# A change to a kernel

A Trainium2 kernel in raw Bass. Each change is traced through the code before it is run; then its result is given, and at the end why.

## The inputs

From the reference program:

~~~python
D_MODEL = 1024
BATCH = 1
SEQ = 256
DEPTH = 2
GRID_W = 64
CTX_LEN = 256
N_HEADS = 8
N_KV_HEADS = 2
HEAD_DIM = 64
GROUP = N_HEADS // N_KV_HEADS
WINDOW = 128
BLOCK = 128
ROPE_BASE = 10000.0
ROPE_FREQS = HEAD_DIM // 4
CONF_W = 256
CONF_K = 31
SC_W = 256
SC_K = 3
FN_W = 256
FN_GROUPS = 4
FN_GROUP_W = FN_W // FN_GROUPS
N_BRANCH = 4
Q_W = N_HEADS * HEAD_DIM
KV_W = N_KV_HEADS * HEAD_DIM
IN_SIZES = (Q_W, KV_W, KV_W, 2 * CONF_W, SC_W, SC_W, SC_W, FN_W, N_BRANCH * D_MODEL)
IN_W = Q_W + 2 * KV_W + 2 * CONF_W + 3 * SC_W + FN_W + N_BRANCH * D_MODEL
D_FF = 2816
FFN_K = 3
EPS = 1e-6
NEG_INF = -1e30
kernel_name = "hybrid_parallel_mixer_dit_block"
_drawn_inputs = setup_inputs
def setup_inputs(seed: int = 0) -> dict:
    key = jax.random.key(seed)
    ks = jax.random.split(key, 25)
    D = D_MODEL
    def nrm(k, shape, s):
        return jax.random.normal(k, shape, jnp.float32) * s
    return {
        "x": nrm(ks[0], (BATCH, SEQ, D), 1.0),
        "c": nrm(ks[1], (BATCH, D), 1.0),
        "ctx": nrm(ks[2], (BATCH, CTX_LEN, D), 1.0),
        "c_ctx": nrm(ks[3], (D,), 1.0),
        "w_ada": nrm(ks[4], (DEPTH, D, 6 * D), 0.5 * D ** -0.5),
        "b_ada": nrm(ks[5], (DEPTH, 6 * D), 0.02),
        "g_mix": 1.0 + nrm(ks[6], (DEPTH, D), 0.02),
        "w_in": nrm(ks[7], (DEPTH, D, IN_W), D ** -0.5),
        "attn_sink": nrm(ks[8], (DEPTH, N_HEADS), 1.0),
        "conf_dw_w": nrm(ks[9], (DEPTH, CONF_K, CONF_W), CONF_K ** -0.5),
        "conf_dw_b": nrm(ks[10], (DEPTH, CONF_W), 0.02),
        "conf_ln_g": 1.0 + nrm(ks[11], (DEPTH, CONF_W), 0.02),
        "conf_ln_b": nrm(ks[12], (DEPTH, CONF_W), 0.02),
        "sc_w": nrm(ks[13], (DEPTH, SC_K, SC_W), SC_K ** -0.5),
        "w_br_attn": nrm(ks[14], (DEPTH, Q_W, D), Q_W ** -0.5),
        "w_br_conf": nrm(ks[15], (DEPTH, CONF_W, D), CONF_W ** -0.5),
        "w_br_sconv": nrm(ks[16], (DEPTH, SC_W, D), SC_W ** -0.5),
        "w_br_fourier": nrm(ks[17], (DEPTH, FN_W, D), FN_W ** -0.5),
        "w_out": nrm(ks[18], (DEPTH, D, D), D ** -0.5),
        "g_ffn": 1.0 + nrm(ks[19], (DEPTH, D), 0.02),
        "w_up": nrm(ks[20], (DEPTH, D, 2 * D_FF), D ** -0.5),
        "ffn_dw_w": nrm(ks[21], (DEPTH, FFN_K, D_FF), FFN_K ** -0.5),
        "ffn_dw_b": nrm(ks[22], (DEPTH, D_FF), 0.02),
        "w_down": nrm(ks[23], (DEPTH, D_FF, D), D_FF ** -0.5),
        "g_final": 1.0 + nrm(ks[24], (D,), 0.02),
    }
def setup_inputs(seed=0):
    import zlib
    import numpy as np
    out = dict(_drawn_inputs(seed))
    spreads = {}
    factors = {'ctx': 3.307,
     'g_mix': 4.827,
     'attn_sink': 8.0,
     'conf_dw_b': 64.0,
     'conf_ln_g': 200.0,
     'conf_ln_b': 200.0,
     'g_ffn': 20.199,
     'ffn_dw_b': 29.533,
     'g_final': 23.077}
    for name, (base, spread) in spreads.items():
        noise = np.random.default_rng([zlib.crc32(name.encode()), seed]).standard_normal(out[name].shape)
        drawn = base * np.exp(spread * noise) if base else spread * noise
        out[name] = __import__('jax').numpy.asarray(drawn.astype(out[name].dtype))
    for name, factor in factors.items():
        out[name] = (out[name] * factor).astype(out[name].dtype)
    return out
~~~

## The kernel

This version passes the check below. Parts that the changes do not touch are left out, as marked.

~~~python
from contextlib import ExitStack
import concourse.bass as bass
from concourse import mybir
F32 = mybir.dt.float32
F32R = mybir.dt.float32r
BF16 = mybir.dt.bfloat16
ALU = mybir.AluOpType
ACT = mybir.ActivationFunctionType
AX = mybir.AxisListType
P = 128
D = 1024
DEPTH = 2
# ... lines 13 to 69 left out
for _name, _n in [("cc", 2 * KD), ("b_ada", DEPTH * ADA_L), ("g_mix", DEPTH * KD), ("g_ffn", DEPTH * KD),
                  ("g_final", KD), ("sink", DEPTH * N_HEADS), ("conf_w", DEPTH * TAPS), ("conf_b", DEPTH * 2),
                  ("ln_g", DEPTH * 2), ("ln_b", DEPTH * 2), ("sc_w", DEPTH * 2 * SC_K),
                  ("ffn_w", DEPTH * 2 * HALF_FF * 3), ("ffn_b", DEPTH * 2 * HALF_FF), ("eps", 1), ("one", 1)]:
# ... lines 74 to 79 left out
    MAT[_name] = _at
    _at += _n
NMAT = _at
def normed(r, s):
    return (2 * r if r < 4 else 7) + s + 1
class Step:
    def __init__(self, n, idx, i=None):
        self.n, self.idx, self.i = n, idx, i
        self.slot = n % SLOTS
    def up(self, base, per=4):
        return base if self.i is None else base + per * self.i
    def filled(self, item, ahead=0):
        p = PLACE[(item, self.n + ahead)]
        per = 0 if self.i is None else (PLACE[(item, self.n + ahead + SLOTS)] - p) * 16 // SLOTS
        return p % SLOTS, self.up(16 * (p // SLOTS + 1), per)
def walk(eng, layer, name, step, lead=0, skip=0, keep=0):
    first, count = layer * PER_LAYER + START[name], LEN[name]
    if lead:
        skip = max(skip, -(-lead // SLOTS))
    groups = (count - keep) // SLOTS
    if groups - skip < 2:
        skip = groups = 0
    for idx in range(lead, min(skip * SLOTS, count)):
        step(Step(first + idx, idx))
    if groups:
        with eng.Fori(skip, groups) as i:
            for j in range(SLOTS):
                step(Step(first + j, j, i))
        lead = 0
    for idx in range(max(lead, groups * SLOTS), count):
        step(Step(first + idx, idx))
def program(nc, io):
    ctx = ExitStack()
    with ctx:
        base = -(-nc.sbuf_base // 32) * 32
        top = [base]
        def at(name, shape, dt, offset):
            return nc.alloc_sbuf_tensor_at(name, [P] + shape, dt, offset=offset)
        def place(name, shape, dt=F32):
            size = 4
            for s in shape:
                size *= s
            offset = top[0]
            top[0] += -(-size // 32) * 32
            return at(name, shape, dt, offset)
        SLOT = HALF_FF * P
        raw = place("raw", [SLOTS, SLOT])
        w_hi = place("w_hi", [SLOTS, SLOT], F32R)
        w_lo = place("w_lo", [SLOTS, SLOT], F32R)
        sum_off = top[0]
        ada_sum = place("ada_sum", [2, KD * P])
        X = place("X", [KD, NT])
        h_off = top[0]
        h_hi = place("h_hi", [KD, NT], F32R)
        h_lo = place("h_lo", [KD, NT], F32R)
        y_off = top[0]
        y_hi = place("y_hi", [8, NT], F32R)
        y_lo = place("y_lo", [8, NT], F32R)
        yc_hi = place("yc_hi", [2, NT], F32R)
        yc_lo = place("yc_lo", [2, NT], F32R)
        top[0] = max(top[0], y_off + 4 * (16 * NT + 2 * NT + 2 * 2 * (SEQ + 2)))
        q_off = top[0]
        q = place("q", [4, NT])
        k_all = place("k", [NT])
        v = place("v", [NT // P, KV_W])
        glu = place("glu", [2, 2, SEQ + 2 * PAD])
        acc = place("acc", [2, NT])
        t_off = top[0]
        prob2 = place("prob", [2, NT])
        probT = place("probT", [2, NT])
        sqb = place("sqb", [NT])
        sqa = place("sqa", [NT])
        mat = place("mat", [NMAT])
        vec = place("vec", [NVEC])
        csil = place("csil", [KD, 2])
        csil_wide = at("csil_wide", [KD, 32], F32, t_off + 4 * NT * 2)
        mod = place("mod", [2, ADA_L, 2])
        gsc = place("gsc", [2, 2, KD])
        nsink = place("nsink", [DEPTH * N_HEADS])
        small = place("small", [2, 6, 2])
# ... lines 160 to 165 stand in the diff
        mg_lo = at("mg_lo", [KD, NT], F32R, y_off + 4 * KD * NT)
        assert y_off + 4 * NT * 2 * HALF_FF <= t_off
        hid_hi = at("hid_hi", [HALF_FF, NT], F32R, y_off)
        hid_lo = at("hid_lo", [HALF_FF, NT], F32R, y_off + 4 * HALF_FF * NT)
        x_in = at("x_in", [KD, NT], F32, q_off)
        ada_first = at("ada_first", [FIRST_SLOTS, KD, 2 * P], F32, y_off)
        assert y_off + 4 * FIRST_SLOTS * KD * 2 * P <= q_off + 4 * 5 * NT
        pc = at("pc", [2, NT], F32, y_off + 4 * 16 * NT)
        cx = at("cx", [2, 2, SEQ + 2], F32, y_off + 4 * 18 * NT)
        tmp = [at(f"tmp{b}", [NT], F32, t_off + 4 * NT * b) for b in range(2)]
        sig = [at(f"sig{b}", [NT], F32, t_off + 4 * NT * (2 + b)) for b in range(2)]
        qsig = [q[:, b, :] for b in range(2)]
        gtmp = [at(f"gtmp{b}", [NT], F32, sum_off + 4 * NT * b) for b in range(2)]
        gsig = [at(f"gsig{b}", [NT], F32, sum_off + 4 * NT * (2 + b)) for b in range(2)]
        assert 4 * NT * 4 <= 4 * 2 * KD * P
        y_out = at("y_out", [KD, SEQ], F32, h_off)
        psA = [ctx.enter_context(nc.psum_tensor(f"psA{b}", [P, 512], F32)) for b in range(4)]
        psB = [ctx.enter_context(nc.psum_tensor(f"psB{b}", [P, 512], F32)) for b in range(4)]
        def reduce_bank(n):
            if n < START["fn"]:
                return psB[0]
            return psB[n % 2 + (2 if START["cf"] <= n < START["out"] else 0)]
        spread_bank = [psB[3], psB[0]]
        out_bank = psB[2]
        def gate_bank(layer, n):
            return psA[2 * layer + n % 2]
        def mix_bank(layer, n):
            return psB[1] if layer and n % 2 else psB[3]
        def turn_bank(layer, half):
            return psB[0 if layer else half]
        def score_bank(layer, half):
            return psA[2 - 2 * layer + half]
        def pair_bank(layer, group, half):
            return psA[(2 * layer + 2 * group) % 4 + half]
        def sem(name):
            return ctx.enter_context(nc.semaphore(name))
        raw_full = [sem(f"raw_full{s}") for s in range(SLOTS)]
        first_in = [sem(f"first_in{c}") for c in range(KD)]
        first_mm, first_row, first_turn, first_mod, wide_zero = map(sem, (
            "first_mm", "first_row", "first_turn", "first_mod", "wide_zero"))
        first_sq, first_sum = sem("first_sq"), sem("first_sum")
        mats_late = sem("mats_late")
        x_full = [sem(f"x_full{j}") for j in range(4)]
        mats_in, vecs_in, x_again, stored = map(sem, ("mats_in", "vecs_in", "x_again", "stored"))
        band_in, band_done, gated = map(sem, ("band_in", "band_done", "gated"))
        head_done, rest_done = sem("head_done"), sem("rest_done")
        chunk_done = sem("chunk_done")
        evac = sem("evac")
        ada_acc, reduced = sem("ada_acc"), sem("ada_reduced")
        folded, v_mm, v_done, inv_col, spread, sq_last, half_done, x_half = map(sem, (
            "folded", "v_mm", "v_done", "inv_col", "spread", "sq_last", "half_done", "x_half"))
        tap_pool = sem("tap_pool")
        csil_done, nsink_done, mod_done, gsc_done = map(sem, ("csil_done", "nsink_done", "mod_done", "gsc_done"))
        sq_done, sq_sum, stat, root, inv, ht, h_head, h_rest = map(sem, (
            "sq_done", "sq_sum", "stat", "root", "inv", "ht", "h_head", "h_rest"))
        pads, rot, rope, fc_mm, fc, fn_mm, fn_head, fn_rest = map(sem, (
            "pads", "rot", "rope", "fc_mm", "fc", "fn_mm", "fn_head", "fn_rest"))
        sc_step, sc_head, sc_rest, sigd = map(sem, ("sc_step", "sc_head", "sc_rest", "sigd"))
        s_mm, negm, expd, den, pn, t_mm, pt, o_mm, o_head, o_rest = map(sem, (
            "s_mm", "negm", "expd", "den", "pn", "t_mm", "pt", "o_mm", "o_head", "o_rest"))
        tap, ln_mean, ln_xc, ln_sq, ln_var, ln_root, ln_inv, ln_n, ln_silu, ln_head, ln_rest = map(sem, (
            "tap", "ln_mean", "ln_xc", "ln_sq", "ln_var", "ln_root", "ln_inv", "ln_n", "ln_silu", "ln_head",
            "ln_rest"))
        m_sum, m_head, m_rest = map(sem, ("m_sum", "m_head", "m_rest"))
        cv, silu, hid_head, hid_rest, fin = map(sem, ("cv", "silu", "hid_head", "hid_rest", "fin"))
        def M(name, n=128, off=0):
            return mat[:, MAT[name] + off:MAT[name] + off + n]
        def V(name, i):
            return vec[:, VEC[name] + i:VEC[name] + i + 1]
        def Vd(name, i):
            return vec[:, bass.ds(VEC[name] + i, 1)]
        def streams(layer):
            return 2 if layer == 0 else 1
        def norm_streams(r):
            return 2 if r < 3 else 1
        def both(ap, T):
            return ap.rearrange("p (s t) -> p s t", s=T // SEQ)
        def branch_sum(layer, o):
            return X[:, o, 0:NT] if layer == 0 else X[:, o, SEQ:NT]
        def f_in(layer, c):
# ... lines 246 to 256 left out
        def at_place(layer, place, late):
            count, every = NB[layer], 1 + layer
            k, odd = divmod(place - late, every)
            return k if odd == 0 and 0 <= k < count else None
# ... lines 261 to 271 left out
        def _(sp):
# ... lines 273 to 296 left out
            for layer in range(DEPTH):
                for name, _, tiles in PHASES:
                    src = io[f"w_{name}{layer}"]
                    def load(st):
# ... lines 301 to 303 left out
                        slot_free(p, 0 if st.i is None else SLOTS * st.i)
                        dst = raw[:, p % SLOTS, 0:tiles * P]
                        if st.i is None:
# ... lines 307 to 325 left out
        def _(pool):
# ... lines 327 to 330 left out
            for layer in range(DEPTH):
# ... lines 332 to 341 left out
                for c in range(2):
                    w = 3 * (2 * layer + c)
                    u = both(pc[:, c, 0:T], T)
                    for step in range(6):
# ... lines 346 to 350 left out
                        elif step in (0, 1, 3):
                            op = pool.tensor_scalar(part if step else u, cx[:, c, 0:S, tap3:tap3 + SEQ],
                                                    V("sc_w", w + tap3), 0.0, ALU.mult, ALU.add)
# ... lines 354 to 360 left out
                for j in range(CONF_K):
                    w = V("conf_w", TAPS * layer + CONF_K + j)
                    src = glu[:, 1, 0:S, j:j + SEQ]
                    if j == 0:
                        pool.tensor_scalar(dst, src, w, V("conf_b", 2 * layer + 1), ALU.mult, ALU.add)\
# ... lines 366 to 394 left out
        def _(pe):
# ... lines 396 to 435 left out
            def reduce_in_front(st):
                if st.i is None and st.n in REDUCE:
                    pe.wait_ge(evac, st.n - SLOTS + 1)
                    reduce_group(REDUCE[st.n], reduce_bank(st.n))
            def reduction_read(st, late=0):
                if st.i is None and st.n - late in REDUCE:
                    pe.wait_ge(mod_done, POS[REDUCE[st.n - late]] + 1)
            def lead(layer, name, T, count, hi, lo, ready, r=None):
# ... lines 444 to 447 left out
                splits = [slice(0, T)] if r is None else [slice(SEQ * s, SEQ * (s + 1)) for s in range(T // SEQ)]
                for s, cols in enumerate(splits):
                    for kk in range(count):
                        if r is not None and s == 0 and kk == 3 and norm_streams(r) > 1:
# ... lines 452 to 518 left out
            for layer in range(DEPTH):
# ... lines 520 to 546 left out
                for idx in range(AHEAD if layer else FIRST_LEAD, LEN["in"]):
# ... lines 548 to 551 left out
                    if layer and idx == 4:
                        pair = [st, Step(n0 + 5, 5)]
                        begin(pair[1])
                        for s in range(2):
# ... lines 556 to 558 left out
                            for one in pair:
                                for kk in range(KD):
                                    mm = product(psA[one.slot][:, cols], one, kk, h_hi[:, kk, cols],
# ... lines 562 to 632 left out
                def attend(place):
                    k = at_place(layer, place, 0)
                    if k is not None:
                        scores(k)
                    k = at_place(layer, place, LATE[layer]["value"])
                    if k is not None:
# ... lines 639 to 641 left out
                def merge(st, hi, lo, tiles, place, mix, wait):
# ... lines 643 to 646 left out
                    if place is not None:
# ... lines 648 to 692 left out
                            pe.wait_ge(ln_root, layer + 1)
                            pe.wait_ge(evac, m0 + 3)
                        else:
                            pe.wait_ge(evac, m0 + 6)
                        for half in range(2):
                            for c in range(4):
                                mm = product(psB[2 * (group % 2) + half][:, 0:T], st, 4 * half + c,
                                             y_hi[:, 4 + c, 0:T], y_lo[:, 4 + c, 0:T], c == 0, c == 3)
                        mm.then_inc(chunk_done, 1)
                    if idx == 4:
                        pe.wait_ge(tap, CONF_K * (layer + 1))
                        pe.wait_ge(tap_pool, POOL_STEPS * (layer + 1))
                        for c in range(2):
                            mm = pe.matmul(psB[2][:, 0:T], M("mean"), acc[:, c, 0:T], start=(c == 0), stop=(c == 1))
                        mm.then_inc(ln_mean, 1)
                    if idx == 6:
                        pe.wait_ge(ln_sq, 2 * layer + 2)
                        pe.wait_ge(evac, m0 + 3)
                        for c, sq in enumerate((sqb, sqa)):
                            mm = pe.matmul(psB[0][:, 0:T], M("mean"), sq[:, 0:T], start=(c == 0), stop=(c == 1))
                        mm.then_inc(ln_var, 1)
                for idx in range(LEN["cf"]):
                    st = Step(n0 + START["cf"] + idx, idx)
                    if idx < 2:
                        pe.wait_ge(sigd, 34 * layer + 18 + 8)
                    pe.wait_ge(evac, m0 + 9 if idx < 2 else st.n - 1)
                    merge(st, yc_hi, yc_lo, 2, None, psB[st.n % 2], [(ln_rest, 2 * layer + 2)])
                def project(st):
                    if st.idx == KD - 1 and T == NT:
                        last_by_stream(st, mg_hi, mg_lo, KD)
                        return
                    reduce_in_front(st)
                    begin(st)
                    for kk in range(KD):
                        mm = product(psA[st.slot][:, 0:T], st, kk, mg_hi[:, kk, 0:T], mg_lo[:, kk, 0:T],
                                     kk == 0, kk == KD - 1)
                    mm.then_inc(chunk_done, 1)
                    reduction_read(st, 1)
                lead(layer, "out", T, KD, mg_hi, mg_lo, (m_rest, 8 * layer))
                walk(pe, layer, "out", project, lead=AHEAD)
                norm_stat(2 * layer + 1)
                for f in range(2):
                    def lift(st):
                        reduce_in_front(st)
                        begin(st)
                        from_h(st, T, psA[st.slot][:, 0:T]).then_inc(chunk_done, 1)
                        reduction_read(st, 1)
                    straight = LEN["up0"] if layer == 0 else 0
                    if f == 0:
                        lead(layer, "up0", T, KD, h_hi, h_lo, (h_rest, 16 * (2 * layer + 1)),
                             2 * layer + 1)
                        walk(pe, layer, "up0", lift, lead=AHEAD, skip=straight)
                    else:
                        walk(pe, layer, "up1", lift, skip=straight)
                    def lower(st):
                        if st.idx == KD - 1 and T == NT and f == 1:
                            last_by_stream(st, hid_hi, hid_lo, HALF_FF)
                            return
                        reduce_in_front(st)
                        begin(st)
                        for c in range(HALF_FF):
                            mm = product(psA[st.slot][:, 0:T], st, c, hid_hi[:, c, 0:T], hid_lo[:, c, 0:T],
                                         c == 0, c == HALF_FF - 1)
                        mm.then_inc(chunk_done, 1)
                        reduction_read(st, 1)
                    name = f"dn{f}"
                    lead(layer, name, T, HALF_FF, hid_hi, hid_lo, (hid_rest, HALF_FF * (2 * layer + f)))
                    walk(pe, layer, name, lower, lead=AHEAD, skip=LEN[name] if layer == 0 else 0)
            norm_stat(2 * DEPTH)
        @block.scalar
        def _(act):
            def head(st, tiles):
                if st.i is None and st.n + AHEAD >= TOTAL:
                    return
                r, full = st.filled("w", AHEAD)
                act.wait_ge(raw_full[r], full)
                if st.n >= 1:
                    act.wait_ge(chunk_done, st.up(st.n))
                s = (st.n + AHEAD) % SLOTS
                act.activation(w_hi[:, s, 0:tiles * P], raw[:, r, 0:tiles * P], ACT.Copy).then_inc(head_done, 1)
# ... lines 773 to 779 stand in the diff
                if count % 8 >= 2:
                    act.wait_ge(sq_sum, 6 * (count // 8 - 1) + count % 8 - 1)
                src = X[:, o, 0:T] if isinstance(o, int) else X[:, bass.ds(o, 1), 0:T].rearrange("p a t -> p (a t)")
                act.activation((sqa if direct else sqb)[:, 0:T], src, ACT.Square).then_inc(sq_done, 1)
            def last_squares(r, written):
                early_table(ACT.Sqrt)
                act.wait_ge(sq_sum, 6 * r)
                for s in range(norm_streams(r)):
                    cols = slice(SEQ * s, SEQ * (s + 1))
                    if written:
                        act.wait_ge(*written[s])
                    act.activation(sqb[:, cols], X[:, KD - 1, cols], ACT.Square).then_inc(sq_last, 1)
            def norm_root(r):
                for s in range(norm_streams(r)):
                    act.wait_ge(stat, normed(r, s))
                    act.activation(root_col[:, 2 * s:2 * s + 2], psB[0][:, 2 * s:2 * s + 2], ACT.Sqrt,
                                   bias=V("eps", 0)).then_inc(root, 1)
            def norm(layer, which):
                r = 2 * layer + which
                if r:
                    norm_root(r)
                for s in range(norm_streams(r)):
                    cols = slice(s * SEQ, (s + 1) * SEQ)
                    for kk in range(KD):
                        if r == 2 and s == 1 and kk in SPLIT_IN_NORM:
                            head(Step(PER_LAYER + SPLIT_IN_NORM[kk], SPLIT_IN_NORM[kk]), SIZE[AHEAD])
                        act.wait_ge(ht, 16 * r + KD * s + kk + 1)
                        act.activation(h_hi[:, kk, cols], tmp[kk % 2][:, cols], ACT.Identity,
                                       bias=mod[:, layer, 24 * which + kk, s:s + 1]).then_inc(h_head, 1)
            act.wait_ge(vecs_in, 16)
            act.activation(csil[:, :, :].rearrange("p k c -> p (k c)"), vec[:, VEC["cc"]:VEC["cc"] + 2 * KD],
                           ACT.Silu)
            act.wait_ge(wide_zero, 1)
            act.activation(csil_wide[:, :, 0:2], vec[:, VEC["cc"]:VEC["cc"] + 2 * KD].rearrange("p (k c) -> p k c", c=2),
                           ACT.Silu).then_inc(csil_done, 1)
            square_buf = [sqa, tmp[0], tmp[1], sqb]
            for kk in range(KD):
                if kk % 2 == 0:
                    act.wait_ge(x_full[kk // 2], 16)
                if kk >= 4:
                    act.wait_ge(first_sum, kk - 3)
                buf = square_buf[kk if kk == 0 else 1 + (kk - 1) % 3]
                act.activation(buf[:, 0:NT], X[:, kk, 0:NT], ACT.Square).then_inc(first_sq, 1)
            early_table(ACT.Sqrt)
            act.wait_ge(stat, 2)
            act.activation(root_col[:, :], psB[0][:, 0:4], ACT.Sqrt, bias=V("eps", 0)).then_inc(root, 2)
            for ahead in range(2):
                head(Step(ahead - AHEAD, 0), 8)
            for c in range(KD):
                if 1 <= c <= 2:
                    head(Step(c + 1 - AHEAD, 0), 8)
                act.wait_ge(first_mm, c + 1)
                if c >= 2:
                    act.wait_ge(first_turn, c - 1)
                act.activation(ada_sum[:, c % 2, 0:2 * P], psB[1][:, 0:2 * P], ACT.Copy).then_inc(first_row, 1)
                for s in range(2):
                    cols = slice(s * SEQ, (s + 1) * SEQ)
                    act.wait_ge(ht, 2 * c + s + 1)
                    act.activation(h_hi[:, c, cols], tmp[c % 2][:, cols], ACT.Identity,
                                   bias=mod[:, 0, c, s:s + 1]).then_inc(h_head, 1)
            for layer in range(DEPTH):
                n0 = layer * PER_LAYER
                T = SEQ * streams(layer)
                if layer:
                    norm(layer, 0)
                for idx in range(LEN["in"]):
                    st = Step(n0 + idx, idx)
                    if st.n and not (layer and idx in SPLIT_IN_NORM.values()):
                        head(st, size(st, layer, "in"))
                    fc0 = 4 * layer
                    if layer == 0 and idx == 8:
                        act.wait_ge(mats_late, 16)
                        act.wait_ge(band_in, 16)
                        act.activation(band[:, 2, :], M("ident"), ACT.Copy).then_inc(band_done, 1)
                        act.activation(band[:, 0:2, :], acc[:, 0, 0:2 * P].rearrange("p (m n) -> p m n", m=2), ACT.Copy)\
                            .then_inc(band_done, 1)
                    if idx == 14:
                        for tb in range(T // P):
                            act.wait_ge(fc_mm, fc0 + tb + 1)
                            act.activation(f_mid(layer, tb), psB[tb][:, :].rearrange("p (c n) -> p c n", c=2),
# ... lines 860 to 873 left out
                def weigh(k, half):
# ... lines 875 to 878 left out
                    act.activation(prob2[:, half, 0:wide(layer, k)], score_bank(layer, half)[:, 0:wide(layer, k)],
                                   ACT.Exp, bias=small[:, b % 2, 1, half:half + 1], scale=HEAD ** -0.5,
                                   accum_out=small[:, b % 2, 2, half:half + 1]).then_inc(expd, 1)
                    if half == 1:
                        act.wait_ge(negm, 4 * b + 4)
                        act.activation(small[:, b % 2, 3, :], small[:, b % 2, 5, :], ACT.Exp).then_inc(expd, 1)
                def share(k):
                    b = b0 + k
                    for half in range(2):
                        act.wait_ge(den, 2 * b + 2)
                        act.activation(prob2[:, half, 0:wide(layer, k)], prob2[:, half, 0:wide(layer, k)], ACT.Copy,
                                       scale=small[:, b % 2, 4, half:half + 1]).then_inc(pn, 1)
# ... lines 891 to 903 left out
                def attend(place):
                    k = at_place(layer, place, LATE[layer]["value"])
                    if k is not None:
# ... lines 907 to 911 left out
                def attend_late(place):
                    k = at_place(layer, place, LATE[layer]["turn"])
                    if k is not None:
                        share(k)
                def gate(name, b, place=None):
                    def step(st):
                        if place is not None:
# ... lines 919 to 926 left out
                        if place is not None:
# ... lines 928 to 943 left out
                for idx in range(LEN["at"]):
# ... lines 945 to 952 left out
                    if idx == 7:
                        act.wait_ge(ln_var, layer + 1)
                        act.activation(sqb[:, 0:T], psB[0][:, 0:T], ACT.Sqrt, bias=V("eps", 0),
                                       scale=float(D // CONF_W)).then_inc(ln_root, 1)
                    if idx == 8:
                        for c in range(2):
                            act.wait_ge(ln_n, 2 * layer + c + 1)
                            act.activation(acc[:, c, 0:T], acc[:, c, 0:T], ACT.Silu, bias=V("ln_b", 2 * layer + c),
                                           scale=V("ln_g", 2 * layer + c)).then_inc(ln_silu, 1)
# ... lines 962 to 987 left out
                for f in range(2):
# ... lines 989 to 993 left out
                    def lift(st):
                        head(st, size(st, layer, f"up{f}"))
                        pair, b = st.idx // 2, (st.idx // 2) % 2
                        if st.idx % 2 == 0:
                            if st.i is not None or st.idx:
# ... lines 999 to 1016 left out
        def _(dve):
            def rest(st, tiles):
                if st.i is None and st.n + AHEAD >= TOTAL:
# ... lines 1020 to 1025 left out
            def size(st, name):
                return SIZE[START[name]] if st.i is not None else SIZE[(st.n + AHEAD) % PER_LAYER]
# ... lines 1028 to 1071 left out
            def ada_behind(st):
                if st.i is None:
# ... lines 1074 to 1150 left out
            for c in range(KD):
                dve.wait_ge(first_turn, c + 1)
                dve.tensor_scalar(mod[:, 0, c, :], psB[2][:, 0:2], V("b_ada", c), None, ALU.add)
                dve.tensor_scalar(gsc[:, 0, :, c], psB[2][:, 2:4], first_bias[:, c:c + 1], V("g_mix", c),
# ... lines 1155 to 1169 left out
            for layer in range(DEPTH):
# ... lines 1171 to 1191 left out
                                              y_hi[:, c, s * SEQ:(s + 1) * SEQ].bitcast(F32), ALU.subtract)\
                                .then_inc(fn_rest, 1)
                    if idx in (14, 16):
                        if layer == 0:
                            ada_behind(st)
                        continue
                    dve.wait_ge(chunk_done, st.n + 1)
                    if idx == 4:
                        dve.tensor_copy(k_all[:, :], ps[:, :]).then_inc(evac, 1)
                    elif idx == 5:
                        dve.tensor_copy(sig[0][:, :], ps[:, :]).then_inc(evac, 1)
                    elif idx < 8:
                        dve.tensor_copy(f_in(layer, idx - 6), ps[:, 0:T]).then_inc(evac, 1)
                    elif idx in (8, 10):
                        dve.tensor_copy(pc[:, (idx - 8) // 2, 0:T], ps[:, 0:T]).then_inc(evac, 1)
                    elif idx in (9, 11):
                        c = (idx - 9) // 2
                        dve.wait_ge(evac, st.n)
                        dve.tensor_tensor(cx[:, c, 0:S, 1:1 + SEQ], both(ps[:, 0:T], T), both(pc[:, c, 0:T], T),
                                          ALU.mult).then_inc(evac, 1)
                    elif idx in (12, 13):
                        dve.tensor_copy(pb(layer, idx - 12), ps[:, 0:T]).then_inc(evac, 1)
                    else:
                        c = (idx - 15) // 2
                        dve.wait_ge(sigd, 34 * layer + c + 1)
                        dve.tensor_tensor(glu[:, c, 0:S, PAD:PAD + SEQ], both(ps[:, 0:T], T),
                                          both(sig[c][:, 0:T], T), ALU.mult).then_inc(evac, 2)
                    if idx == 8:
                        dve.wait_ge(v_mm, layer + 1)
                        dve.tensor_copy(v[:, :, :].rearrange("p b n -> p (b n)"), psB[2][:, :]).then_inc(v_done, 1)
                    if 6 <= idx < 11:
                        j = idx - 6
                        dst = q[:, j, 0:SEQ] if j < 4 else k_all[:, 0:SEQ]
                        r = 15 * layer + 3 * j
                        dve.wait_ge(rot, 5 * layer + j + 1)
                        if j >= 2:
                            dve.wait_ge(rope, r - 3)
                        dve.tensor_tensor(tmp[j % 2][:, 0:SEQ], psB[1 + 2 * (j % 2)][:, 0:SEQ], M("sin", SEQ),
                                          ALU.mult).then_inc(rope, 1)
                        dve.tensor_tensor(dst, dst, M("cos", SEQ), ALU.mult).then_inc(rope, 1)
                        dve.wait_ge(rope, r + 2)
                        dve.tensor_tensor(dst, dst, tmp[j % 2][:, 0:SEQ], ALU.add).then_inc(rope, 1)
                    ada_behind(st)
                def conv_tap(j):
                    w = V("conf_w", TAPS * layer + j)
                    src, dst = glu[:, 0, 0:S, j:j + SEQ], both(acc[:, 0, 0:T], T)
                    if j == 0:
                        dve.wait_ge(evac, n0 + LEN["in"])
                        op = dve.tensor_scalar(dst, src, w, V("conf_b", 2 * layer), ALU.mult, ALU.add)
                    else:
                        dve.wait_ge(tap, CONF_K * layer + j)
                        op = dve.scalar_tensor_tensor(dst, src, w, dst, ALU.mult, ALU.add)
                    op.then_inc(tap, 1)
                un, b0 = batches(layer), B0[layer]
                def peak(k):
                    _, _, t = un[k]
                    b = b0 + k
                    sm = small[:, b % 2, :, :]
                    sink = nsink[:, layer * N_HEADS + t:layer * N_HEADS + t + 5:4]
                    for half in range(2):
                        dve.wait_ge(s_mm, 2 * b + half + 1)
                        dve.tensor_reduce(sm[:, 0, half:half + 1], score_bank(layer, half)[:, 0:wide(layer, k)], AX.X,
                                          ALU.max).then_inc(negm, 1)
                    dve.wait_ge(negm, 4 * b + 2)
                    dve.scalar_tensor_tensor(sm[:, 1, :], sm[:, 0, :], -HEAD ** -0.5, sink, ALU.mult, ALU.min)\
                        .then_inc(negm, 1)
                    dve.wait_ge(negm, 4 * b + 3)
                    dve.tensor_tensor(sm[:, 5, :], sm[:, 1, :], sink, ALU.subtract).then_inc(negm, 1)
                def weight_sum(k):
                    b = b0 + k
                    sm = small[:, b % 2, :, :]
                    dve.wait_ge(expd, 3 * b + 3)
                    dve.tensor_tensor(sm[:, 4, :], sm[:, 2, :], sm[:, 3, :], ALU.add).then_inc(den, 1)
                    dve.wait_ge(den, 2 * b + 1)
                    dve.reciprocal(sm[:, 4, :], sm[:, 4, :]).then_inc(den, 1)
                def attended_rest(k):
                    s, qi, t = un[k]
                    c0 = SEQ * s + P * qi
                    dve.wait_ge(o_head, b0 + k + 1)
                    dve.tensor_tensor(y_lo[:, 4 + t, c0:c0 + P], out_bank[:, 0:P],
# ... lines 1272 to 1277 stand in the diff
                        o = st.idx
# ... lines 1279 to 1290 stand in the diff
                                weight_sum(place)
                        dve.wait_ge(sigd, 34 * layer + 2 + 8 * b + o + 1)
                        dve.wait_ge(chunk_done, st.n + 1)
                        sg = (sig if b == 3 else gsig)[st.n % 2][:, 0:T]
                        ps = (psB[st.n % 2] if b == 3 else mix_bank(layer, st.n))[:, 0:T]
                        if b == 0:
                            t = branch_sum(layer, o)
                        else:
                            t = (tmp if b == 3 else gtmp)[st.n % 2][:, 0:T]
                            g = 8 * (b - 1) + o
# ... lines 1301 to 1308 stand in the diff
                            dve.tensor_tensor(y_lo[:, 2 + c, 0:T], pc[:, c, 0:T],
                                              y_hi[:, 2 + c, 0:T].bitcast(F32), ALU.subtract).then_inc(sc_rest, 1)
                        if layer == 0:
                            ada_behind(st)
                    return step
                def merged_rest(o):
                    dve.wait_ge(m_head, 8 * layer + o + 1)
                    dve.scalar_tensor_tensor(mg_lo[:, o, 0:T], branch_sum(layer, o), 0.5,
                                             mg_hi[:, o, 0:T].bitcast(F32), ALU.mult, ALU.subtract).then_inc(m_rest, 1)
                for idx in range(LEN["fn"]):
                    branch("fn", 0, idx)(Step(n0 + START["fn"] + idx, idx))
                for idx in range(LEN["sc"]):
                    branch("sc", 1, 8 + idx)(Step(n0 + START["sc"] + idx, idx))
                m0 = n0 + START["at"]
                for idx in range(LEN["at"]):
                    st = Step(m0 + idx, idx)
                    group, part = AT_ORDER[idx]
                    rest(st, size(st, "at"))
                    k = at_place(layer, 16 + idx, LATE[layer]["value"])
                    if k is not None:
                        attended_rest(k)
                    if idx == 7:
                        dve.wait_ge(ln_root, layer + 1)
                        dve.reciprocal(sqb[:, 0:T], sqb[:, 0:T]).then_inc(ln_inv, 1)
                        dve.wait_ge(ln_inv, layer + 1)
                        for c in range(2):
                            dve.tensor_tensor(acc[:, c, 0:T], acc[:, c, 0:T], sqb[:, 0:T], ALU.mult)\
                                .then_inc(ln_n, 1)
                    if idx == 9:
                        for c in range(2):
                            dve.wait_ge(ln_head, 2 * layer + c + 1)
                            dve.tensor_tensor(yc_lo[:, c, 0:T], acc[:, c, 0:T], yc_hi[:, c, 0:T].bitcast(F32),
                                              ALU.subtract).then_inc(ln_rest, 1)
                    if part == 2:
                        for half in range(2):
                            o = 2 * group + half
                            if half == 0:
                                dve.wait_ge(sigd, 34 * layer + 2 + 16 + o + 2)
                                if group == 1:
                                    dve.wait_ge(o_mm, b0 + len(un))
                                dve.wait_ge(chunk_done, st.n + 1)
                                dve.wait_ge(m_sum, 24 * layer + 8 + o)
                            sg, t = (gsig, qsig, sig, qsig)[group][half], (gtmp if group == 0 else tmp)[half]
                            op = dve.scalar_tensor_tensor(t[:, 0:T], sg[:, 0:T], 1.0,
                                                          psB[2 * (group % 2) + half][:, 0:T], ALU.add, ALU.mult)
                        op.then_inc(evac, 3)
                    if idx == 4:
                        dve.wait_ge(ln_mean, layer + 1)
                        for c in range(2):
                            dve.scalar_tensor_tensor(acc[:, c, 0:T], psB[2][:, 0:T], -float(D // CONF_W),
                                                     acc[:, c, 0:T], ALU.mult, ALU.add).then_inc(ln_xc, 1)
                    if layer == 0:
                        if idx == 5:
                            dve.wait_ge(m_sum, 10)
                        ada_behind(st)
                for idx in range(LEN["cf"]):
                    branch("cf", 3)(Step(n0 + START["cf"] + idx, idx))
                merged_rest(KD - 1)
                def residual(name, which, r, ada_col):
                    def step(st):
                        rest(st, size(st, name))
                        if r is not None and st.idx > 0:
                            add_square(8 * r + st.idx - 1, T)
                        by_stream = r is not None and st.idx == KD - 1 and S == 2
                        if by_stream:
                            dve.wait_ge(half_done, r)
                        else:
                            dve.wait_ge(chunk_done, st.up(st.n + 1))
                        o = st.up(st.idx)
                        for s in range(S):
                            bank = psA[st.slot]
                            if by_stream and s == 1:
                                op.then_inc(x_half, 1)
                                dve.wait_ge(chunk_done, st.n + 1)
                                bank = psB[1]
                            cols = slice(s * SEQ, (s + 1) * SEQ)
                            old = x_in if layer == 0 and name == "out" else X
                            if st.i is None:
                                dst, src = X[:, st.idx, cols], old[:, st.idx, cols]
                                g = mod[:, layer, ada_col + st.idx, s:s + 1]
# ... lines 1389 to 1403 left out
                for f in range(2):
                    p0 = HALF_FF * (2 * layer + f)
                    def lift(st):
# ... lines 1407 to 1421 left out
                        else:
                            dve.wait_ge(silu, st.up(p0 + pair + 1, 2))
                            if st.i is not None or pair >= 2:
# ... lines 1425 to 1438 left out
            for kk in range(KD):
                dve.scalar_tensor_tensor(y_out[:, kk, :], X[:, kk, 0:SEQ], V("g_final", kk), spread_bank[0][:, 0:SEQ],
# ... lines 1441 to 1470 left out
    for axis in range(2):
# ... lines 1472 to 1476 left out
def kernel(**inputs):
# ... lines 1478 to 1512 left out
    vec[:, VEC["one"]] = 1.0
# ... lines 1514 to 1518 left out
    for layer in range(DEPTH):
# ... lines 1520 to 1545 left out
~~~

## The check

Each version is built for the chip and then run in the instruction-level simulator with its race detector on. The run must end, and the outputs must be finite and agree with the reference within bounds. A version can fail by a data race, a semaphore race, a deadlock, NaN or inf, wrong values, a read of memory that it has not written, or a refusal by the build. The simulator fills memory that was never written with NaN and refuses most reads of bytes that still belong to an earlier tile. The race detector takes semaphore waits and drains, with what follows from them, as order. Queue order serves between TensorE's matmuls and transposes, except in the row-tile case below; on another engine it does not order a compute instruction's write after an earlier compute instruction's read, whatever the distance. It also counts as data races, when nothing orders them, two engines on one PSUM bank and 32-partition quadrant, reads included; two matmuls from different row tiles of one tiling mode into one bank and quadrant; and two Pool instructions in which different Q7 cores both read or both write the same 16 partitions, the cores being counted from each operand's start partition. A wait on an engine's compute instruction covers its earlier compute instructions. Most reads of SBUF or PSUM bytes last written under another tensor's name are refused, padding included.

## Change 1, to the kernel above

~~~diff
--- before.py
+++ after.py
@@ -160,6 +160,7 @@
         band = at("band", [3, P], BF16, top[0])
         top[0] += 2 * 3 * P
         root_col = place("root_col", [NT // P])
+        spare = place("spare", [1])
         ada_part = place("ada_part", [2, P * KD // 32])
         assert top[0] <= nc.sbuf_usable_end, (top[0], nc.sbuf_usable_end)
         mg_hi = at("mg_hi", [KD, NT], F32R, y_off)
@@ -773,7 +774,7 @@
             def size(st, layer, name):
                 return SIZE[START[name]] if st.i is not None else SIZE[(st.n + AHEAD) % PER_LAYER]
             def early_table(func):
-                act.activation(small[:, 0, 0, 0:1], V("one", 0), func)
+                act.activation(spare[:, 0:1], V("one", 0), func)
             def square(count, o, T, direct, before):
                 if before is not None:
                     act.wait_ge(*before)
@@ -1272,6 +1273,9 @@
                                       y_hi[:, 4 + t, c0:c0 + P].bitcast(F32), ALU.subtract).then_inc(o_rest, 1)
                 def branch(name, b, place=None):
                     def step(st):
+                        k = at_place(layer, place, 0) if place is not None else None
+                        if k is not None and layer:
+                            peak(k)
                         rest(st, size(st, name))
                         if name == "cf" and st.idx > 0:
                             merged_rest(st.idx - 1)
@@ -1279,12 +1283,13 @@
                         if place is not None:
                             if 2 * place < CONF_K:
                                 conv_tap(2 * place)
-                            k = at_place(layer, place, 0)
-                            if k is not None:
+                            if k is not None and layer == 0:
                                 peak(k)
                             k = at_place(layer, place, LATE[layer]["value"])
                             if k is not None:
                                 attended_rest(k)
+                            if layer and place % 2:
+                                weight_sum(place // 2)
                             if 2 * place + 1 < CONF_K:
                                 conv_tap(2 * place + 1)
                             if layer == 0:
@@ -1301,8 +1306,6 @@
                             if g >= 2:
                                 dve.wait_ge(m_sum, 24 * layer + g - (o > 0))
                         dve.scalar_tensor_tensor(t, sg, 1.0, ps, ALU.add, ALU.mult).then_inc(evac, 1)
-                        if place is not None and layer and place % 2:
-                            weight_sum(place // 2)
                         if name == "fn" and o in (5, 6):
                             c = o - 5
                             dve.wait_ge(sc_head, 2 * layer + c + 1)
~~~

### Trace

1. Hunks in order.
 - `spare = place("spare", [1])`: a new 4-byte fp32 column, padded to 32 bytes, ahead of `ada_part`.
 - `early_table` now writes `spare[:, 0:1]` instead of `small[:, 0, 0, 0:1]`.
 - `branch.step` computes `k` first; in layer 1, `peak(k)` runs ahead of `rest`. It touches `s_mm`, `negm`, `small` rows 0, 1 and 5, and `score_bank` psA[0..1].
 - In layer 0 `peak(k)` keeps its place. In layer 1 `weight_sum(place // 2)` moves in front of the odd conv tap. It touches `expd`, `den` and `small` rows 2, 3 and 4.
 - The old `weight_sum` behind the evacuation is removed.

2. The new tensor. `place` advances `top`, so `spare` shares no bytes with another name. `ada_part` moves by 32 bytes, and every later `at(...)` overlay uses offsets taken before it. The total cannot be formed from the printed lines, and growth is one 32-byte unit. A [128,1] fp32 SBUF output is legal for ScalarE. Nobody reads `spare`, so no read of unwritten bytes arises. Its input `V("one", 0)` is filled by the vector load, awaited by `act.wait_ge(vecs_in, 16)`.

3. Could repeated writes to `spare` race? Only ScalarE writes it. The Trainium skill states that ScalarE's queue is strict FIFO, though FIFO issue is not by itself a completion claim. Between the printed calls there are real waits: after the first `early_table(ACT.Sqrt)`, ScalarE waits `stat` 2 and later `ht`. `last_squares` is followed by `norm_root`'s wait on `stat`, which depends on later ScalarE results such as `sq_last`. A wait met through a later ScalarE increment covers the earlier table write. Other call sites are left out. Removing the write from `small` also removes a conflict with `peak`'s write of `sm[:, 0, 0:1]` at even batches, which matters now that `peak` comes sooner.

4. Trips of the moved code in layer 1. `at_place(1, place, 0)` uses `every = 2`, so k = 0, 1, ..., 7 at places 0, 2, ..., 14, with eight batches from two query blocks and four head pairs. `weight_sum(place // 2)` runs at places 1, 3, ..., 15 with k = 0..7. At place 0: `peak(0)`, rest, tap 0, tap 1, evacuation. At place 1: rest, tap 2, `weight_sum(0)`, tap 3, evacuation. At place 8: `peak(4)`; at place 15: `weight_sum(7)`, and taps stop since 30 < 31 but 31 is not. For "cf", `place` is None, so `k` is None and neither call happens. The order peak(k), weight_sum(k), peak(k+1) is unchanged, so `negm` and `den` counts keep their meaning.

5. Could `peak(k)` ahead of `rest(st)` hang? `peak` waits `s_mm` 2b+2, from PE `scores(k)` at the same place. `rest(st)` fills weights for `st.n + AHEAD`. ScalarE's `head` waits `chunk_done >= st.n` before filling that slot, and the opening fills weights 0 to 3 around `if st.n`, which fits AHEAD = 3 and four slots. PE at step n thus needs the `rest` of step n-3, already issued. Scores must also be free of the previous batch's readers: `peak(k-1)` at place 2k-2 and `weigh(k-1, ...)`, whose last Exp was already awaited by `weight_sum(k-1)` at place 2k-1. The body of `scores` is left out, but no printed line makes it wait for this step's `rest`. Closed on the printed lines.

6. Could `weight_sum(k)` ahead of the evacuation at place 2k+1 hang? It waits `expd` 3b+3. Those Exps need `negm` up to 4b+4, issued by `peak(k)` at place 2k. The printed part of `weigh` needs nothing else from VectorE. If ScalarE issues the last Exp behind the gate of place 2k+1, that gate needs PE's gate product in `gate_bank(1, n)`, psA[2] or psA[3], and evacuations from earlier steps. The weights again come from step n-3. A cycle would need ScalarE to wait for the evacuation of place 2k+1 before that Exp. The deciding lines 919 to 943 are left out; the printed ones contain no such wait.

7. Reuse of `small[:, b % 2]`. `peak(k)` rewrites rows 0, 1 and 5 last used by batch b-2. Row 0's read incremented `negm` to 4(b-2)+3, awaited in `peak(k-2)`. Rows 1 and 5 were read by ScalarE, whose third Exp is awaited by `weight_sum(k-2)`. VectorE's row 1 read for `sm[:, 5, :]` gives `negm` 4(b-2)+4, which ScalarE awaits before that third Exp; so `expd` orders it too. For place 8, k = 4, batch k = 2 was closed at place 5. No write meets an open read.

8. Row 4: `weight_sum(k)` overwrites what `share(k-2)` read as scale. The ordering is the `expd` 3b+3 wait, which covers earlier ScalarE instructions, and its value has not changed. The order of `share` on ScalarE has not changed either. The reciprocal still waits `den` 2b+1, as the Trainium skill requires for a same-engine read after write on VectorE.

9. Which engines lost cover? A wait on `den` used to cover the evacuation of place 2k+1, and a wait on `negm` used to cover `rest` and an even tap. Tap results have their own wait: PE waits `tap` at `CONF_K * (layer + 1)`. Weights have `rest_done`, and `head` relies on `chunk_done`. Evacuated tiles are signalled by `evac`, which PE awaits in the printed phases and which now covers more. Whether ScalarE's gate uses `den` as its only leave to overwrite `gsig` lies in left-out lines; `sigd` and `evac` are the printed signals for that buffer.

10. PSUM overlap: `peak(k)` reads psA[0..1] after `s_mm`. In "fn" and "sc", where `peak` runs, layer 1 gates use psA[2..3], mixes psB[1] and psB[3]. ScalarE's `weigh` follows `negm`. The moved read keeps both guards, so no bank is shared unordered.

11. Weighing: no certain fault appears. The riskiest access is `weight_sum`'s `expd` wait ahead of the same step's evacuation, closed by `peak` at the preceding place and the printed `weigh` needing only `negm`. Next comes the reuse of `small`, closed by `dve.wait_ge(expd, 3 * b + 3)`. The residual risk is a hidden ScalarE wait. The forecast is a pass.

Verdict before the run: it passes the check (chance of passing: 79 in 100).

### Result

The version passed the check. It also gave the right result on a Trainium2 chip.

## Why change 1 passed

A near version failed with a data race:

~~~text
RaceCondition: Single-core race (core 0)
WRITE(small_76) without proper synchronization with prior op WRITE(small_76) which is Activation instruction #498, but this WRITE is only synchronized with Activation instructions through #497.
Prior Instruction I-10355 : ACT Activation out=[dt.float32@small_76_set:[[24, 128], [1, 1]]] in=[dt.float32@vec_70_set+493:[[494, 128], [1, 1]], 0, 1, 0] func=ActivationFunctionType.Exp 
Current Instruction I-12984 : DVE TensorReduce wait:S[s_mm]>=33 out=[dt.float32@small_76_set:[[24, 128], [1, 1]]] in=[dt.float32@psA0_set:[[512, 128], [1, 512]]] op=AluOpType.max axis=AxisListType.X  update:S[negm]++1
~~~

From that version to this one:

~~~diff
--- before.py
+++ after.py
@@ -161,4 +161,5 @@
         top[0] += 2 * 3 * P
         root_col = place("root_col", [NT // P])
+        spare = place("spare", [1])
         ada_part = place("ada_part", [2, P * KD // 32])
         assert top[0] <= nc.sbuf_usable_end, (top[0], nc.sbuf_usable_end)
@@ -774,5 +775,5 @@
                 return SIZE[START[name]] if st.i is not None else SIZE[(st.n + AHEAD) % PER_LAYER]
             def early_table(func):
-                act.activation(small[:, 0, 0, 0:1], V("one", 0), func)
+                act.activation(spare[:, 0:1], V("one", 0), func)
             def square(count, o, T, direct, before):
                 if before is not None:
~~~

The change could most easily have broken where `peak(k)` moved ahead of `rest` in layer 1. Its `dve.tensor_reduce(sm[:, 0, half:half + 1], ...)` writes column 0 of `small` at even batches, and it now runs without the waits inside `rest` in front of it.

The near version kept `act.activation(small[:, 0, 0, 0:1], V("one", 0), func)`. Its message names an ACT Exp (I-10355, input from `vec`, output in `small`) and a DVE max reduce (I-12984) that waits `s_mm` 33. Since the wait is `2 * b + half + 1`, that is b = 16, half 0, an even batch, so both write `small[:, 0, 0, 0:1]`. VectorE was synchronized with Activation only through #497, one short of the table write, #498. The `s_mm` wait orders TensorE's scores, not that write. The message shows the missing order; that `rest`'s wait on a later ScalarE instruction had supplied it before the move is likely, as those lines are not printed.

The line that keeps this version right is `act.activation(spare[:, 0:1], V("one", 0), func)`. `spare = place("spare", [1])` gives it bytes of its own, which no printed line reads and only ScalarE writes. The deciding rule, from the check and the message, is that two engines' writes to the same bytes need a semaphore order.

The trace in hindsight. The forecast was right. Step 3 decided it: moving the write off `small` "removes a conflict with `peak`'s write of `sm[:, 0, 0:1]` at even batches, which matters now that `peak` comes sooner". The near run confirms this, though step 11 ranks other accesses as riskiest.

Step 7's "No write meets an open read" holds for the batch reads; the near version's fault was a write against a write.

Steps 3, 5, 6 and 9 rested partly on left-out lines: other `early_table` calls, the body of `scores`, the gate's waits. The pass settles the doubts about a hang and `gsig` for the check.

To carry over. When a block is moved ahead of a call that holds waits, list every other engine's write to the block's output bytes, throwaway writes such as a table warm-up included, and check which remaining wait covers each.
